# A change to a kernel

A Trainium2 kernel in Tile. Each change is traced through the code before it is run; then its result is given, and at the end why.

## The inputs

From the reference program:

~~~python
D_MODEL = 1024
BATCH = 1
SEQ = 1024
DEPTH = 1
DEC_BATCH = 1
DEC_SEQ = 512
PAST_LEN = 128
HEAD_DIM = 128
N_Q_HEADS = 8
N_KV_HEADS = 2
GROUP = N_Q_HEADS // N_KV_HEADS
Q_WIDTH = N_Q_HEADS * HEAD_DIM
KV_WIDTH = N_KV_HEADS * HEAD_DIM
WINDOW = 128
BLOCK = 128
ROT_DIM = HEAD_DIM // 4
ROPE_THETA = 500000.0
NEG_BIG = -1e30
LRU_WIDTH = 1280
LRU_BLOCKS = 10
LRU_BLOCK_DIM = LRU_WIDTH // LRU_BLOCKS
CONV_WIDTH = 4
CONV_PAD_LEFT = 2
LRU_C = 8.0
N_DIRS = 2
D_FF = ((8 * D_MODEL // 3 + 255) // 256) * 256
EPS = 1e-6
IN_WIDTH = Q_WIDTH + 2 * KV_WIDTH + 2 * LRU_WIDTH + 2 * D_MODEL
kernel_name = "hybrid_swa_rglru_parallel_encoder"
_drawn_inputs = setup_inputs
def setup_inputs(seed: int = 0) -> dict:
    key = jax.random.key(seed)
    ks = jax.random.split(key, 24)
    f32 = jnp.float32
    def nrm(k, shape, fan_in):
        return jax.random.normal(k, shape, f32) * (fan_in ** -0.5)
    def gain(k):
        return 1.0 + 0.05 * jax.random.normal(k, (DEPTH, D_MODEL), f32)
    a0 = jax.random.uniform(ks[12], (DEPTH, N_DIRS, LRU_WIDTH), f32, 0.9, 0.999)
    sig = a0 ** (1.0 / LRU_C)
    lam = jnp.log(sig) - jnp.log1p(-sig)
    return {
        "x_prompt": jax.random.normal(ks[0], (BATCH, SEQ, D_MODEL), f32),
        "x_sample": jax.random.normal(ks[1], (DEC_BATCH, DEC_SEQ, D_MODEL), f32),
        "norm_mix_pre": gain(ks[2]),
        "w_in": nrm(ks[3], (DEPTH, D_MODEL, IN_WIDTH), D_MODEL),
        "attn_sink": 0.5 * jax.random.normal(ks[4], (DEPTH, N_Q_HEADS), f32),
        "conv_w": nrm(ks[5], (DEPTH, CONV_WIDTH, LRU_WIDTH), CONV_WIDTH),
        "conv_b": 0.02 * jax.random.normal(ks[6], (DEPTH, LRU_WIDTH), f32),
        "lru_w_a": nrm(ks[7], (DEPTH, N_DIRS, LRU_BLOCKS, LRU_BLOCK_DIM, LRU_BLOCK_DIM), LRU_BLOCK_DIM),
        "lru_b_a": 0.02 * jax.random.normal(ks[8], (DEPTH, N_DIRS, LRU_WIDTH), f32),
        "lru_w_i": nrm(ks[9], (DEPTH, N_DIRS, LRU_BLOCKS, LRU_BLOCK_DIM, LRU_BLOCK_DIM), LRU_BLOCK_DIM),
        "lru_b_i": 0.02 * jax.random.normal(ks[10], (DEPTH, N_DIRS, LRU_WIDTH), f32),
        "lru_lambda": lam,
        "w_attn_proj": nrm(ks[13], (DEPTH, Q_WIDTH, D_MODEL), Q_WIDTH),
        "w_rec_proj": nrm(ks[14], (DEPTH, LRU_WIDTH, D_MODEL), LRU_WIDTH),
        "w_out": nrm(ks[15], (DEPTH, D_MODEL, D_MODEL), D_MODEL),
        "norm_mix_post": gain(ks[16]),
        "norm_ffn_pre": gain(ks[17]),
        "w_ffn_in": nrm(ks[18], (DEPTH, D_MODEL, 2 * D_FF), D_MODEL),
        "w_ffn_out": nrm(ks[19], (DEPTH, D_FF, D_MODEL), D_FF),
        "norm_ffn_post": gain(ks[20]),
    }
def setup_inputs(seed=0):
    import zlib
    import numpy as np
    out = dict(_drawn_inputs(seed))
    spreads = {}
    factors = {'attn_sink': 8.0, 'lru_b_a': 8.0, 'lru_b_i': 8.0}
    for name, (base, spread) in spreads.items():
        noise = np.random.default_rng([zlib.crc32(name.encode()), seed]).standard_normal(out[name].shape)
        drawn = base * np.exp(spread * noise) if base else spread * noise
        out[name] = __import__('jax').numpy.asarray(drawn.astype(out[name].dtype))
    for name, factor in factors.items():
        out[name] = (out[name] * factor).astype(out[name].dtype)
    return out
~~~

## The kernel

This version passes the check below.

~~~python
from contextlib import ExitStack
import numpy as np
import concourse.bass as bass
import concourse.tile as tile
from concourse import mybir
from concourse._compat import with_exitstack
F32 = mybir.dt.float32
F32R = mybir.dt.float32r
I32 = mybir.dt.int32
AF = mybir.ActivationFunctionType
ALU = mybir.AluOpType
PSUM = bass.MemoryType.PSUM
DRAM = bass.MemoryType.DRAM
D = 1024
KD = 8
T = 1536
CH = 512
SEQS = ((0, 1024), (1024, 512))
NB = 12
HD = 128
NQ = 8
NKV = 2
GRP = 4
NL = 10
FF = 2816
KF = 22
EPS = 1e-6
SCALE = 1.0 / float(np.sqrt(128.0))
NEG = -1e30
BLK_SEQ = [(0, 8)] * 8 + [(8, 12)] * 4
O_CONVW, O_CONVB, O_BA, O_BI, O_LAM = 0, 40, 50, 70, 90
O_NPRE, O_NPOST, O_NFFN, O_NFPOST, O_SINK = 110, 118, 126, 134, 142
NPAR = 150
LN2_HI = 0.693145751953125
LN2_LO = 1.42860682030941723212e-06
LOG2E = 1.4426950408889634
@with_exitstack
def layer(ctx, tc, xT, par, w_z, w_v, w_g, w_pa, w_pr, w_o, w_fi, w_fo, rope, cst, yT):
    nc = tc.nc
    pe, act, dve, pool, sp = nc.tensor, nc.scalar, nc.vector, nc.gpsimd, nc.sync
    ctx.enter_context(tc.manual_schedule())
    def f32(ap):
        return ap.bitcast(F32)
    dram = ctx.enter_context(tc.tile_pool(name="dram", bufs=1, space=DRAM))
    qsp = [dram.tile([128, T], F32, name=f"qsp{h}", tag=f"qsp{h}") for h in range(NQ)]
    ksp = [dram.tile([128, T], F32, name=f"ksp{h}", tag=f"ksp{h}") for h in range(NKV)]
    vsp = dram.tile([128, NB, 256], F32, name="vsp", tag="vsp")
    rsp = [dram.tile([128, T], F32, name=f"rsp{h}", tag=f"rsp{h}") for h in range(NL)]
    gsp = [dram.tile([128, T], F32, name=f"gsp{h}", tag=f"gsp{h}") for h in range(16)]
    asp = [dram.tile([128, T], F32, name=f"asp{h}", tag=f"asp{h}") for h in range(NQ)]
    const = ctx.enter_context(tc.tile_pool(name="const", bufs=1))
    P_ = const.tile([128, NPAR], F32, name="par")
    sp.dma_start(P_, par)
    cs = const.tile([128, 512], F32, name="cst")
    ident = cs[:, 0:128]
    mask = cs[:, 128:512]
    ones = const.tile([128, 128], F32, name="ones")
    dve.memset(ones, 1.0)
    lru = const.tile([128, 4, 20], F32, name="lru")
    negc, halfc = lru[:, 0, :], lru[:, 1, :]
    eps_t = const.tile([128, 1], F32, name="eps_t")
    dve.memset(eps_t, EPS)
    def rstd_from2(ps, out, t1, t2):
        act.activation(out, ps, AF.Abs_reciprocal_sqrt, bias=eps_t, scale=1.0 / D)
        dve.tensor_scalar(out=t2, in0=ps, scalar1=-0.5 / D, scalar2=-0.5 * EPS, op0=ALU.mult, op1=ALU.add)
        dve.tensor_tensor(out=t1, in0=out, in1=out, op=ALU.mult)
        dve.tensor_tensor(out=t1, in0=t1, in1=t2, op=ALU.mult)
        dve.scalar_tensor_tensor(out=out, in0=t1, scalar=1.5, in1=out, op0=ALU.add, op1=ALU.mult)
    def rstd_from(ps, out, t1, n):
        rstd_from2(ps[:, :n], out[:, :n], t1[:, :n], t1[:, n:2 * n])
    def softplus_const(pl):
        def t(nm):
            return pl.tile([128, 20], F32, name=nm)
        ay, kf, f, e, w, w2, p, r = (t(x) for x in ("ay", "kf", "fr", "ee", "ww", "w2", "pp", "rr"))
        ki = pl.tile([128, 20], I32, name="ki")
        lam = P_[:, O_LAM:O_LAM + 20]
        dve.tensor_scalar(out=ay, in0=lam, scalar1=-1.0, scalar2=None, op0=ALU.mult)
        dve.tensor_tensor(out=ay, in0=ay, in1=lam, op=ALU.max)
        dve.tensor_scalar(out=ay, in0=ay, scalar1=87.0, scalar2=None, op0=ALU.min)
        dve.tensor_scalar(out=kf, in0=ay, scalar1=LOG2E, scalar2=None, op0=ALU.mult)
        dve.tensor_copy(ki, kf)
        dve.tensor_copy(kf, ki)
        dve.tensor_scalar(out=f, in0=kf, scalar1=LN2_HI, scalar2=None, op0=ALU.mult)
        dve.tensor_tensor(out=f, in0=f, in1=ay, op=ALU.subtract)
        dve.scalar_tensor_tensor(out=f, in0=kf, scalar=LN2_LO, in1=f, op0=ALU.mult, op1=ALU.add)
        fact = [1.0]
        for j in range(1, 12):
            fact.append(fact[-1] * j)
        dve.tensor_scalar(out=p, in0=f, scalar1=1.0 / fact[11], scalar2=1.0 / fact[10],
                          op0=ALU.mult, op1=ALU.add)
        for j in range(9, -1, -1):
            dve.tensor_tensor(out=p, in0=p, in1=f, op=ALU.mult)
            dve.tensor_scalar(out=p, in0=p, scalar1=1.0 / fact[j], scalar2=None, op0=ALU.add)
        dve.tensor_scalar(out=kf, in0=kf, scalar1=-8388608.0, scalar2=127.0 * 8388608.0,
                          op0=ALU.mult, op1=ALU.add)
        dve.tensor_copy(ki, kf)
        dve.tensor_tensor(out=e, in0=p, in1=ki.bitcast(F32), op=ALU.mult)
        dve.tensor_scalar(out=w, in0=e, scalar1=2.0, scalar2=None, op0=ALU.add)
        dve.reciprocal(w, w)
        dve.tensor_tensor(out=w, in0=w, in1=e, op=ALU.mult)
        dve.tensor_tensor(out=w2, in0=w, in1=w, op=ALU.mult)
        dve.tensor_scalar(out=p, in0=w2, scalar1=1.0 / 19.0, scalar2=1.0 / 17.0,
                          op0=ALU.mult, op1=ALU.add)
        for j in (15.0, 13.0, 11.0, 9.0, 7.0, 5.0, 3.0):
            dve.tensor_tensor(out=p, in0=p, in1=w2, op=ALU.mult)
            dve.tensor_scalar(out=p, in0=p, scalar1=1.0 / j, scalar2=None, op0=ALU.add)
        dve.tensor_tensor(out=p, in0=p, in1=w2, op=ALU.mult)
        dve.tensor_tensor(out=p, in0=p, in1=w, op=ALU.mult)
        dve.tensor_tensor(out=p, in0=p, in1=w, op=ALU.add)
        dve.tensor_scalar(out=r, in0=lam, scalar1=-1.0, scalar2=0.0, op0=ALU.mult, op1=ALU.max)
        dve.scalar_tensor_tensor(out=r, in0=p, scalar=2.0, in1=r, op0=ALU.mult, op1=ALU.add)
        dve.tensor_scalar(out=negc, in0=r, scalar1=-8.0, scalar2=None, op0=ALU.mult)
        dve.tensor_scalar(out=halfc, in0=r, scalar1=4.0, scalar2=None, op0=ALU.mult)
    wp = ctx.enter_context(tc.tile_pool(name="wp", bufs=1))
    sides = {}
    def wpair(nm):
        t = wp.tile([128, 2, 1024], F32R, name=nm, tag="w", bufs=3)
        return t[:, 0, :], t[:, 1, :]
    def split(x, hi, lo, eng):
        act.activation(hi, x, AF.Copy)
        eng.tensor_tensor(out=lo, in0=x, in1=f32(hi), op=ALU.subtract)
    class Stream:
        def __init__(self, specs):
            self.specs, self.raws, self.hls = specs, {}, {}
            self.nl = self.ns = self.i = 0
        def load_to(self, j):
            while self.nl < min(j, len(self.specs)):
                src = self.specs[self.nl][0]
                n = src.shape[1]
                r = wp.tile([128, 1024], F32, name=f"wr{self.nl}", tag="wraw", bufs=3)
                sp.dma_start(r[:, :n], src)
                self.raws[self.nl] = r[:, :n]
                self.nl += 1
        def split_to(self, j):
            while self.ns < min(j, len(self.specs)):
                self.load_to(self.ns + 1)
                _, alloc, eng = self.specs[self.ns]
                x = self.raws.pop(self.ns)
                n = x.shape[1]
                hi, lo = alloc(f"w{self.ns}")
                split(x, hi[:, :n], lo[:, :n], eng)
                self.hls[self.ns] = (hi, lo)
                self.ns += 1
        def next(self, ls=2):
            self.split_to(self.i + 1)
            w = self.hls.pop(self.i)
            self.i += 1
            self.ahead(ls)
            return w
        def ahead(self, ls=2):
            self.split_to(self.i + ls)
            self.load_to(self.ns + 3)
    def mm3(ps, ws, rhs, start=True, stop=True):
        for _ in mm3_steps(ps, ws, rhs, start, stop):
            pass
    def mm3_steps(ps, ws, rhs, start=True, stop=True):
        n = len(ws)
        for k, (wh, wl) in enumerate(ws):
            xh, xl = rhs[k]
            pe.matmul(ps, wh, xh, start=start and k == 0, stop=False)
            pe.matmul(ps, wh, xl, start=False, stop=False)
            pe.matmul(ps, wl, xh, start=False, stop=stop and k == n - 1)
            yield
    def wk(w, nk=8, m=128):
        return [(w[0][:, k * m:(k + 1) * m], w[1][:, k * m:(k + 1) * m]) for k in range(nk)]
    ZK, ZQ, ZRX, ZRG, ZGA = 0, 2, 10, 20, 30
    NHALF = 4
    cpools = {}
    def unit(nm, tag="u1"):
        return cpools[tag].tile([128, 2, CH], F32R, name=nm, tag=tag)
    def upair(nm):
        return [unit(f"{nm}{x}").rearrange("p a b -> p (a b)") for x in "hl"]
    def bpair(nm):
        t = b0.tile([128, 2, 1024], F32R, name=nm, tag="bw", bufs=1)
        return t[:, 0, :], t[:, 1, :]
    specs = [(w_v[j], wpair, pool) for j in range(2)] + [(w_z[ZK], wpair, pool), (w_z[ZK + 1], bpair, pool)]
    specs += [(w_z[ZQ + j], wpair, pool) for j in range(NQ)]
    for n in range(NL):
        specs += [(w_z[ZRX + n], wpair, pool), (w_z[ZRG + n], wpair, pool), (w_g[n], wpair, pool)]
    specs += [(w_z[ZGA + j], wpair, pool) for j in range(16)]
    for c in range(3):
        for m in range(0, KD, 4):
            specs += [(w_pa[m + i], wpair, pool) for i in range(4)]
            for i in range(4):
                specs += [(w_pr[m + i, :, 0:1024], wpair, pool), (w_pr[m + i, :, 1024:1280], wpair, pool)]
        specs += [(w_o[m], wpair if m < 3 else upair, dve) for m in range(KD)]
        for j in range(KF):
            specs += [(w_fi[j], upair if 2 <= j < NHALF else wpair, pool),
                      (w_fi[KF + j], upair if 1 <= j < NHALF else wpair, pool)]
        for m in range(KD):
            specs += [(w_fo[m, :, 0:1024], wpair, pool), (w_fo[m, :, 1024:2048], wpair, pool),
                      (w_fo[m, :, 2048:2816], wpair, pool)]
    ws = Stream(specs)
    hp_cm = tc.tile_pool(name="hp", bufs=1, side="right")
    hp = hp_cm.__enter__()
    H = [[hp.tile([128, 2, CH], F32R, name=f"h{k}_{c}") for k in range(KD)] for c in range(3)]
    def hs(c, lo=0, hi=CH):
        return [(H[c][k][:, 0, lo:hi], H[c][k][:, 1, lo:hi]) for k in range(KD)]
    b0_cm = tc.tile_pool(name="b0", bufs=2, reuse_waits="tile")
    b0 = b0_cm.__enter__()
    ps0_cm = tc.tile_pool(name="ps0", bufs=6, space=PSUM)
    ps0 = ps0_cm.__enter__()
    xs = {}
    def load_x(c, k0, k1):
        for k in range(k0, k1):
            x = b0.tile([128, CH], F32, name=f"x{c}_{k}", tag="x", bufs=10)
            sp.dma_start(x, xT[k * 128:(k + 1) * 128, c * CH:(c + 1) * CH])
            xs[c, k] = x
    for hf in range(2):
        for k in range(KD):
            if hf == 0:
                xs[0, k] = b0.tile([128, CH], F32, name=f"x0_{k}", tag="x", bufs=10)
            sp.dma_start(xs[0, k][:, hf * 256:hf * 256 + 256], xT[k * 128:(k + 1) * 128, hf * 256:hf * 256 + 256])
        if hf == 0:
            ws.load_to(2)
    ws.load_to(3)
    load_x(1, 0, 2)
    rope_t = b0.tile([32, 2, 1024], F32, name="rope_t", bufs=1)
    sp.dma_start(rope_t, rope)
    sp.dma_start(cs, cst)
    def stats_in(c, t0=0, t1=CH):
        acc = b0.tile([128, CH], F32, name=f"acc{c}_{t0}", tag="acc")[:, t0:t1]
        for k in range(KD):
            x = xs[c, k][:, t0:t1]
            if k == 0:
                act.activation(acc, x, AF.Square)
            else:
                sq = b0.tile([128, CH], F32, name=f"sq{c}_{k}", tag="sq")[:, t0:t1]
                act.activation(sq, x, AF.Square)
                dve.tensor_tensor(out=acc, in0=acc, in1=sq, op=ALU.add)
        return acc
    def rstd_in(c, acc, n=CH):
        ps = ps0.tile([128, CH], F32, name=f"pst{c}", tag="st", bufs=1)
        pe.matmul(ps[:, :n], ones, acc, start=True, stop=True)
        rstd = b0.tile([128, CH], F32, name=f"rstd{c}", tag="rstd")
        t1 = b0.tile([128, 2 * CH], F32, name=f"nt{c}", tag="nt", bufs=1)
        rstd_from(ps, rstd, t1, n)
        return rstd[:, :n]
    def norm_in(c, rstd, t0=0, t1=CH, eng=pool):
        for k in range(KD + 1):
            if k < KD:
                hf = b0.tile([128, CH], F32, name=f"hf{c}_{k}", tag="hf", bufs=3)[:, :t1 - t0]
                dve.scalar_tensor_tensor(out=hf, in0=xs[c, k][:, t0:t1], scalar=P_[:, O_NPRE + k:O_NPRE + k + 1],
                                         in1=rstd, op0=ALU.mult, op1=ALU.mult)
            if k > 0:
                hi, lo = H[c][k - 1][:, 0, t0:t1], H[c][k - 1][:, 1, t0:t1]
                split(prev, hi, lo, eng)
            prev = hf
    def rope_evac(ps, dst, t0, n=CH):
        st = b0.tile([128, CH], F32, name="qst", tag="qst", bufs=3)[:, :n]
        act.activation(st, ps[:, :n], AF.Copy)
        sw = b0.tile([32, CH], F32, name="qsw", tag="qsw", bufs=1)[:, :n]
        p0 = t0 % 1024
        dve.stream_shuffle(sw, st[0:32, :], mask=list(range(16, 32)) + list(range(16)))
        dve.tensor_tensor(out=sw, in0=sw, in1=rope_t[:, 1, p0:p0 + n], op=ALU.mult)
        dve.tensor_tensor(out=st[0:32, :], in0=st[0:32, :], in1=rope_t[:, 0, p0:p0 + n], op=ALU.mult)
        dve.tensor_tensor(out=st[0:32, :], in0=st[0:32, :], in1=sw, op=ALU.add)
        pool.dma_start(dst[:, t0:t0 + n], st)
    def v_block(b):
        ps = ps0.tile([128, 256], F32, name=f"psv{b}", tag="z")
        xr = []
        for k in range(KD):
            wt, o = wvt[k // 4], (k % 4) * 256
            xr.append((wt[0][:, o:o + 256], wt[1][:, o:o + 256]))
        mm3(ps, hs(b // 4, (b % 4) * 128, (b % 4) * 128 + 128), xr)
        st = b0.tile([128, 256], F32, name="vst", tag="vst", bufs=3)
        act.activation(st, ps, AF.Copy)
        pool.dma_start(vsp[:, b, :], st)
    def k_part(j, t0, n):
        ps = ps0.tile([128, CH], F32, name=f"psk{j}_{t0}", tag="z")
        c, o = t0 // CH, t0 % CH
        mm3(ps[:, :n], wk(wkq[j]), hs(c, o, o + n))
        rope_evac(ps, ksp[j], t0, n)
    acc = stats_in(0, 0, 256)
    rstd = rstd_in("0a", acc, 256)
    wvt = [ws.next(0) for _ in range(2)]
    norm_in(0, rstd, 0, 256, dve)
    acc = stats_in(0, 256, 512)
    v_block(0)
    v_block(1)
    rstd = rstd_in("0b", acc, 256)
    wkq = [ws.next(0) for _ in range(2)]
    norm_in(0, rstd, 256, 512, dve)
    load_x(1, 2, 8)
    acc = stats_in(1)
    for j in range(2):
        k_part(j, 0, 256)
    v_block(2)
    v_block(3)
    rstd = rstd_in(1, acc)
    norm_in(1, rstd)
    load_x(2, 0, 8)
    for j in range(2):
        k_part(j, 256, 256)
    acc = stats_in(2)
    for b in range(4, 8):
        v_block(b)
    rstd = rstd_in(2, acc)
    norm_in(2, rstd)
    for j in range(2):
        k_part(j, 512, CH)
    for b in range(8, 12):
        v_block(b)
    ws.ahead(2)
    for j in range(2):
        k_part(j, 1024, CH)
    softplus_const(b0)
    for dst in qsp:
        w = ws.next()
        for c in range(3):
            ps = ps0.tile([128, CH], F32, name=f"psq{c}", tag="z")
            mm3(ps, wk(w), hs(c))
            rope_evac(ps, dst, c * CH)
    ps0_cm.__exit__(None, None, None)
    b0_cm.__exit__(None, None, None)
    la_cm = tc.tile_pool(name="la", bufs=1, reuse_waits="tile")
    la = la_cm.__enter__()
    psA_cm = tc.tile_pool(name="psA", bufs=8, space=PSUM, reuse_waits="tile")
    psA = psA_cm.__enter__()
    rx = la.tile([128, 1541], F32, name="rx")
    pool.memset(rx[:, 0:2], 0.0)
    pool.memset(rx[:, 1026:1028], 0.0)
    pool.memset(rx[:, 1540:1541], 0.0)
    RXC = (2, 514, 1028)
    RXS = ((0, 0, 1024), (1026, 1024, 512))
    def chain_gates(n, gps, xc):
        R, I = {}, {}
        for d in range(2):
            for nm, dic, off in (("r", R, O_BA), ("i", I, O_BI)):
                dic[d] = la.tile([128, T], F32, name=f"{nm}{n}_{d}", tag=f"{nm}{d}")
                for c in range(3):
                    act.activation(dic[d][:, c * CH:(c + 1) * CH], gps[(d, nm, c)], AF.Sigmoid,
                                   bias=P_[:, off + d * NL + n:off + d * NL + n + 1])
            dve.tensor_tensor(out=I[d], in0=I[d], in1=xc, op=ALU.mult)
        return R, I
    def chain_coeffs(n, R, I):
        S = {}
        for d in range(2):
            S[d] = la.tile([128, T], F32, name=f"s{n}_{d}", tag=f"s{d}")
            act.activation(S[d], R[d], AF.Tanh, scale=halfc[:, d * NL + n:d * NL + n + 1])
        for d in range(2):
            act.activation(R[d], R[d], AF.Exp, scale=negc[:, d * NL + n:d * NL + n + 1])
        for d in range(2):
            act.activation(S[d], S[d], AF.Sqrt)
        for d in range(2):
            dve.tensor_tensor(out=I[d], in0=I[d], in1=S[d], op=ALU.mult)
            dve.scalar_tensor_tensor(out=I[d], in0=R[d], scalar=1.0, in1=I[d], op0=ALU.add, op1=ALU.mult)
        return S
    def chain_scan(n, R, I, S):
        for d in range(2):
            for s0, sl in SEQS:
                o, a, u = (x[:, s0:s0 + sl] for x in (S[d], R[d], I[d]))
                if d == 1:
                    o, a, u = o[:, ::-1], a[:, ::-1], u[:, ::-1]
                dve.tensor_tensor_scan(out=o, data0=a, data1=u, initial=0.0, op0=ALU.mult, op1=ALU.add)
    def chain_out(n, S, gel):
        pool.tensor_tensor(out=S[0], in0=S[0], in1=S[1], op=ALU.add)
        pool.tensor_tensor(out=gel, in0=S[0], in1=gel, op=ALU.mult)
        pool.dma_start(rsp[n], gel)
    pend = None
    for n in range(NL):
        w = ws.next()
        pss = []
        for c in range(3):
            ps = psA.tile([128, CH], F32, name=f"prx{n}_{c}", tag="z")
            mm3(ps, wk(w), hs(c))
            pss.append(ps)
        if pend:
            pend += (chain_coeffs(*pend[:3]),)
        for c in range(3):
            act.activation(rx[:, RXC[c]:RXC[c] + CH], pss[c], AF.Copy)
        xc = la.tile([128, T], F32, name=f"xc{n}", tag="xc")
        xh = la.tile([128, T], F32R, name=f"xh{n}", tag="xh")
        xl = la.tile([128, T], F32R, name=f"xl{n}", tag="xl")
        cw = [P_[:, O_CONVW + 4 * n + j:O_CONVW + 4 * n + j + 1] for j in range(4)]
        for r0, s0, sl in RXS:
            dve.tensor_scalar(out=xc[:, s0:s0 + sl], in0=rx[:, r0:r0 + sl], scalar1=cw[0],
                              scalar2=P_[:, O_CONVB + n:O_CONVB + n + 1], op0=ALU.mult, op1=ALU.add)
            for j in range(1, 4):
                dve.scalar_tensor_tensor(out=xc[:, s0:s0 + sl], in0=rx[:, r0 + j:r0 + j + sl], scalar=cw[j],
                                         in1=xc[:, s0:s0 + sl], op0=ALU.mult, op1=ALU.add)
            act.activation(xh[:, s0:s0 + sl], xc[:, s0:s0 + sl], AF.Copy)
        for r0, s0, sl in RXS:
            dve.tensor_tensor(out=xl[:, s0:s0 + sl], in0=xc[:, s0:s0 + sl], in1=f32(xh[:, s0:s0 + sl]),
                              op=ALU.subtract)
        if pend:
            chain_scan(*pend[:3], pend[4])
        w = ws.next()
        gel = la.tile([128, T], F32, name=f"gel{n}", tag="gel", bufs=2)
        for c in range(3):
            ps = psA.tile([128, CH], F32, name=f"prg{n}_{c}", tag="z")
            mm3(ps, wk(w), hs(c))
            act.activation(gel[:, c * CH:(c + 1) * CH], ps, AF.Gelu_apprx_tanh)
        w = ws.next()
        if pend:
            chain_out(n - 1, pend[4], pend[3])
        gps = {}
        for j in range(4):
            for c in range(3):
                ps = psA.tile([128, CH], F32, name=f"pg{n}_{j}_{c}", tag="z")
                mm3(ps, [(w[0][:, j * 128:(j + 1) * 128], w[1][:, j * 128:(j + 1) * 128])],
                    [(xh[:, c * CH:(c + 1) * CH], xl[:, c * CH:(c + 1) * CH])])
                gps[(j // 2, "ri"[j % 2], c)] = ps
        pend = (n, *chain_gates(n, gps, xc), gel)
    def gates():
        for j in range(16):
            w = ws.next()
            for c in range(3):
                ps = cpools["zps"](f"pgt{j}_{c}")
                for _ in mm3_steps(ps, wk(w), hs(c)):
                    yield
                st = cpools["zst"](f"gst{j}_{c}")
                act.activation(st, ps, AF.Copy)
                pool.dma_start(gsp[j][:, c * CH:(c + 1) * CH], st)
    ga = gates()
    cpools["zps"] = lambda nm: psA.tile([128, CH], F32, name=nm, tag="z")
    cpools["zst"] = lambda nm: la.tile([128, CH], F32, name=nm, tag="x" + "hlc"[int(nm[-1])])
    S_last = chain_coeffs(*pend[:3])
    ZA = 26
    for i in range(24):
        next(ga)
    chain_scan(*pend[:3], S_last)
    for i in range(24, ZA):
        next(ga)
    chain_out(NL - 1, S_last, pend[3])
    psA_cm.__exit__(None, None, None)
    la_cm.__exit__(None, None, None)
    b1_cm = tc.tile_pool(name="b1", bufs=2, reuse_waits="tile")
    b1 = b1_cm.__enter__()
    ps1_cm = tc.tile_pool(name="ps1", bufs=1, space=PSUM, reuse_waits="tile")
    ps1 = ps1_cm.__enter__()
    CHB = [(0, 5), (3, 8), (8, 12)]
    GROUPS = [(kv, c) for c in range(3) for kv in range(2)]
    def att_load(kv, c):
        b_lo, b_hi = CHB[c]
        nb = b_hi - b_lo
        def load(nm, src):
            r = b1.tile([128, 640], F32, name=f"{nm}{kv}{c}", tag="braw", bufs=2)
            n = src.shape[1] * (src.shape[2] if len(src.shape) > 2 else 1)
            sp.dma_start(r[:, :n] if len(src.shape) == 2 else r[:, :n].rearrange("p (b d) -> p b d", d=128), src)
            return r[:, :n]
        def qsrc(g):
            return qsp[kv * GRP + g][:, c * CH:(c + 1) * CH]
        kr = load("kr", ksp[kv][:, b_lo * 128:b_hi * 128])
        vr = load("vr", vsp[:, b_lo:b_hi, kv * 128:(kv + 1) * 128])
        yield
        kh = b1.tile([128, 2, 640], F32R, name=f"kh{kv}{c}", tag="kh", bufs=1)
        split(kr, kh[:, 0, :nb * 128], kh[:, 1, :nb * 128], dve)
        qr = [load("qr0", qsrc(0))]
        yield
        vh = b1.tile([128, 2, 640], F32R, name=f"vh{kv}{c}", tag="vh", bufs=2)
        split(vr, vh[:, 0, :nb * 128], vh[:, 1, :nb * 128], dve)
        qr.append(load("qr1", qsrc(1)))
        yield
        qs = []
        for g in range(GRP):
            qh = b1.tile([128, 2, CH], F32R, name=f"qh{kv}{c}{g}", tag="qh", bufs=6)
            split(qr[g], qh[:, 0, :], qh[:, 1, :], dve)
            qs.append(qh)
            if g < 2:
                qr.append(load(f"qr{g + 2}", qsrc(g + 2)))
            if g < GRP - 1:
                yield
        yield {"b_lo": b_lo, "k": kh, "v": vh.rearrange("p a (b d) -> p a b d", d=128), "q": qs}
    def att_scores(kv, c, b, d, out):
        s0, s1 = BLK_SEQ[b]
        w0, w1 = max(b - 1, s0), min(b + 2, s1)
        n = (w1 - w0) * 128
        mo = (w0 - (b - 1)) * 128
        sm = b1.tile([128, 4, 4], F32, name=f"sm{kv}{b}", tag="sm", bufs=4)
        Ps = []
        for g in range(GRP):
            ps = ps1.tile([128, 384], F32, name=f"pss{kv}{b}{g}", tag="s", bufs=2)
            qo = (b - 4 * c) * 128
            ko = (w0 - d["b_lo"]) * 128
            qh, kh = d["q"][g], d["k"]
            mm3(ps[:, :n], [(qh[:, 0, qo:qo + 128], qh[:, 1, qo:qo + 128])],
                [(kh[:, 0, ko:ko + n], kh[:, 1, ko:ko + n])])
            p = b1.tile([128, 384], F32, name=f"p{kv}{b}{g}", tag="p", bufs=5)
            dve.tensor_tensor_reduce(out=p[:, :n], in0=ps[:, :n], in1=mask[:, mo:mo + n], scale=SCALE,
                                     scalar=P_[:, O_SINK + kv * GRP + g:O_SINK + kv * GRP + g + 1],
                                     op0=ALU.add, op1=ALU.max, accum_out=sm[:, 0, g:g + 1])
            dve.tensor_scalar(out=sm[:, 0, g:g + 1], in0=sm[:, 0, g:g + 1], scalar1=-1.0, scalar2=None, op0=ALU.mult)
            act.activation(p[:, :n], p[:, :n], AF.Exp, bias=sm[:, 0, g:g + 1], accum_out=sm[:, 1, g:g + 1])
            Ps.append(p)
            yield
        dve.tensor_tensor(out=sm[:, 2, :], in0=P_[:, O_SINK + kv * GRP:O_SINK + (kv + 1) * GRP], in1=sm[:, 0, :],
                          op=ALU.add)
        act.activation(sm[:, 2, :], sm[:, 2, :], AF.Exp)
        dve.tensor_tensor(out=sm[:, 3, :], in0=sm[:, 1, :], in1=sm[:, 2, :], op=ALU.add)
        dve.reciprocal(sm[:, 3, :], sm[:, 3, :])
        for g in range(GRP):
            dve.tensor_scalar(out=Ps[g][:, :n], in0=Ps[g][:, :n], scalar1=sm[:, 3, g:g + 1], scalar2=None, op0=ALU.mult)
        out.append((kv, c, b, w0, w1, Ps, d))
    def att_trans(kv, c, b, w0, w1, Ps, d, out):
        pts = []
        for j in range(w1 - w0):
            pt = ps1.tile([128, 512], F32, name=f"pt{kv}{b}{j}", tag="t", bufs=2)
            for g in range(GRP):
                pe.transpose(pt[:, g * 128:(g + 1) * 128], Ps[g][:, j * 128:(j + 1) * 128], ident)
            p2 = b1.tile([128, 2, 512], F32R, name=f"p2{kv}{b}{j}", tag="p2", bufs=3)
            act.activation(p2[:, 0, :], pt, AF.Copy)
            dve.tensor_tensor(out=p2[:, 1, :], in0=pt, in1=f32(p2[:, 0, :]), op=ALU.subtract)
            pts.append(p2)
            yield
        out.append((kv, c, b, w0, w1, pts, d))
    def att_pv(kv, c, b, w0, w1, pts, d):
        ps = ps1.tile([128, 512], F32, name=f"po{kv}{b}", tag="o", bufs=1)
        vh = d["v"]
        o = w0 - d["b_lo"]
        for _ in mm3_steps(ps, [(vh[:, 0, o + j, :], vh[:, 1, o + j, :]) for j in range(w1 - w0)],
                           [(p[:, 0, :], p[:, 1, :]) for p in pts]):
            yield
        st = b1.tile([128, GRP, 128], F32, name=f"ast{kv}{b}", tag="ast", bufs=2)
        act.activation(st, ps.rearrange("p (g q) -> p g q", q=128), AF.Copy)
        for g in range(GRP):
            pool.dma_start(asp[kv * GRP + g][:, b * 128:(b + 1) * 128], st[:, g, :])
    def attention():
        d = None
        ld = att_load(*GROUPS[0])
        for _ in range(7):
            d = next(ld)
            yield
        s1 = None
        for i, (kv, c) in enumerate(GROUPS):
            for b in range(4 * c, 4 * c + 4):
                o1, o2 = [], []
                if s1 is not None:
                    for _ in att_trans(*s1, o2):
                        if b == 4 * c:
                            d = next(ld, None) or d
                        yield
                if b == 4 * c:
                    for x in ld:
                        d = x or d
                yield from att_scores(kv, c, b, d, o1)
                s1 = o1[0]
                if o2:
                    for _ in att_pv(*o2[0]):
                        if b == 4 * c + 3 and i + 1 < len(GROUPS):
                            next(ld)
                        yield
                if b == 4 * c + 1 and i + 1 < len(GROUPS):
                    ld = att_load(*GROUPS[i + 1])
                    next(ld)
        o2 = []
        yield from att_trans(*s1, o2)
        yield from att_pv(*o2[0])
    def split_unit(x, u):
        split(x, u[:, 0, :], u[:, 1, :], dve)
        return u[:, 0, :], u[:, 1, :]
    at = attention()
    A_STEPS = 7 + 6 * 16 + 68 + 68 + 1
    Z0, Z_STEPS = 60, 13 * 24
    cpools["zps"] = lambda nm: ps1.tile([128, CH], F32, name=nm, tag="z", bufs=3)
    cpools["zst"] = lambda nm: b1.tile([128, CH], F32, name=nm, tag="gst", bufs=2)
    for i in range(ZA, Z0):
        next(ga)
    ia = 0
    for i in range(Z_STEPS - Z0):
        next(ga)
        while ia * (Z_STEPS - Z0) < (i + 1) * A_STEPS and ia < A_STEPS:
            next(at, None)
            ia += 1
    for _ in at:
        pass
    b1_cm.__exit__(None, None, None)
    pre_cm = tc.tile_pool(name="pre", bufs=1, reuse_waits="tile")
    pre = pre_cm.__enter__()
    def ar_src(c, k):
        return (asp[k] if k < 8 else rsp[k - 8])[:, c * CH:(c + 1) * CH]
    AR, raws = [], []
    cpools["zst"] = lambda nm: pre.tile([128, CH], F32, name=nm, tag="gst", bufs=2)
    for i in range(3 * 24):
        next(ga, None)
        if i % 4 == 0 and i < 64:
            r = pre.tile([128, CH], F32, name=f"arr{i}", tag="arr", bufs=2)
            sp.dma_start(r, ar_src(0, i // 4))
            raws.append(r)
        if i % 4 == 3 and len(AR) < 16:
            k = len(AR)
            AR.append(split_unit(raws[k], pre.tile([128, 2, CH], F32R, name=f"ar0_{k}")))
    for _ in ga:
        pass
    ps1_cm.__exit__(None, None, None)
    hp_cm.__exit__(None, None, None)
    cp = ctx.enter_context(tc.tile_pool(name="cp", bufs=1, side="right", reuse_waits="tile"))
    u2p = ctx.enter_context(tc.tile_pool(name="u2", bufs=10, side="right", reuse_waits="tile"))
    psC = ctx.enter_context(tc.tile_pool(name="psC", bufs=7, space=PSUM, reuse_waits="tile"))
    cpools["u2"] = u2p
    def t2(nm, tag, bufs):
        return cp.tile([128, CH], F32, name=nm, tag=tag, bufs=bufs)
    def th(nm, tag, bufs):
        return cp.tile([128, 256], F32, name=nm, tag=tag, bufs=bufs)
    def halves(u, hf):
        return u[0][:, hf * 256:(hf + 1) * 256], u[1][:, hf * 256:(hf + 1) * 256]
    class Norm:
        def __init__(self, nm, n):
            self.nm, self.n, self.k = nm, n, 0
            self.acc = [th(f"acc{nm}{i}", "acc", 2) for i in range(n // 256)]
        def square(self, src):
            self.sq = []
            for i, a in enumerate(self.acc):
                sq = a if self.k == 0 else th(f"sq{self.nm}", "sq", 3)
                act.activation(sq, src[:, i * 256:(i + 1) * 256], AF.Square)
                self.sq.append(sq)
            self.k += 1
        def accumulate(self, eng=dve):
            for a, sq in zip(self.acc, self.sq):
                if sq is not a:
                    eng.tensor_tensor(out=a, in0=a, in1=sq, op=ALU.add)
        def add(self, src, eng):
            self.square(src)
            self.accumulate(eng)
        def rstd(self):
            n = 256 * len(self.acc)
            ps = psC.tile([128, CH], F32, name=f"st{self.nm}", tag="st", bufs=1)
            for i, a in enumerate(self.acc):
                pe.matmul(ps[:, i * 256:(i + 1) * 256], ones, a, start=True, stop=True)
            r = t2(f"r{self.nm}", "rst", 1)[:, :n]
            t1 = t2(f"t{self.nm}", "gat", 4)
            if n == 256:
                rstd_from(ps, r, t1, n)
            else:
                t3 = t2(f"u{self.nm}", "gat", 4)
                rstd_from2(ps, r, t1, t3)
            return r
    def both_norms(c, hf, mix, X, H2, n1):
        sl = slice(hf * 256, (hf + 1) * 256)
        r = n1.rstd()
        yield
        n2 = Norm(f"b{c}{hf}", 256)
        for m in range(KD + 2):
            if m < KD:
                dve.tensor_tensor(out=mix[m][:, sl], in0=mix[m][:, sl], in1=r, op=ALU.mult)
            if 0 < m <= KD:
                dve.tensor_tensor(out=X[m - 1][:, sl], in0=X[m - 1][:, sl], in1=mix[m - 1][:, sl], op=ALU.add)
            if m > 1:
                n2.accumulate()
            if 0 < m <= KD:
                n2.square(X[m - 1][:, sl])
            if m % 2 == 1:
                yield
        r = n2.rstd()
        yield
        prev = None
        for m in range(KD + 1):
            if m < KD:
                h = th(f"hf{c}{hf}{m}", "sq", 3)
                dve.scalar_tensor_tensor(out=h, in0=X[m][:, sl], scalar=P_[:, O_NFFN + m:O_NFFN + m + 1], in1=r,
                                         op0=ALU.mult, op1=ALU.mult)
            if m > 0:
                split(prev, H2[m - 1][:, 0, sl], H2[m - 1][:, 1, sl], dve)
            prev = h
            if m % 2 == 0 and m:
                yield
    def last_norm(c, fo, X, n3):
        r = n3.rstd()
        yield
        for m in range(KD):
            dve.tensor_tensor(out=fo[m], in0=fo[m], in1=r, op=ALU.mult)
            pool.tensor_tensor(out=fo[m], in0=fo[m], in1=X[m], op=ALU.add)
            sp.dma_start(yT[m * 128:(m + 1) * 128, c * CH:(c + 1) * CH], fo[m])
            yield
    def ar_load(c, ahead):
        while len(raws) < min(len(AR) + ahead, 18):
            r = t2(f"arr{c}_{len(raws)}", "gat", 4)
            sp.dma_start(r, ar_src(c, len(raws)))
            raws.append(r)
    fin = iter(())
    for c in range(3):
        c0, c1 = c * CH, (c + 1) * CH
        def ar_next():
            ar_load(c, 1)
            k = len(AR)
            AR.append(split_unit(raws[k], unit(f"ar{c}_{k}", "u1" if c else "u2")))
            ar_load(c, 2)
        def g_load(m):
            g1, g2 = t2(f"ga{c}_{m}", "gat", 4), t2(f"gr{c}_{m}", "gat", 4)
            sp.dma_start(g1, gsp[m][:, c0:c1])
            sp.dma_start(g2, gsp[8 + m][:, c0:c1])
            return g1, g2
        M = []
        gnext = None
        for m in range(0, KD, 4):
            pas = []
            for i in range(4):
                w = ws.next()
                ps = psC.tile([128, CH], F32, name=f"pa{c}_{m + i}", tag="z")
                mm3(ps, wk(w), AR[:8])
                pas.append(ps)
                if m == 0:
                    for _ in range(4):
                        if len(AR) < 18:
                            ar_next()
                next(fin, None)
                next(fin, None)
            for i in range(4):
                g1, g2 = gnext or g_load(m + i)
                gnext = g_load(m + i + 1) if m + i < KD - 1 else None
                act.activation(g1, g1, AF.Sigmoid)
                act.activation(g2, g2, AF.Sigmoid)
                w1 = ws.next()
                ps = psC.tile([128, CH], F32, name=f"pr{c}_{m + i}", tag="z")
                mm3(ps, wk(w1), AR[8:16], stop=False)
                w2 = ws.next()
                mm3(ps, wk(w2, 2), AR[16:18], start=False)
                dve.tensor_tensor(out=g1, in0=g1, in1=pas[i], op=ALU.mult)
                dve.tensor_tensor(out=g2, in0=g2, in1=ps, op=ALU.mult)
                dve.tensor_tensor(out=g2, in0=g2, in1=g1, op=ALU.add)
                u = unit(f"M{c}_{m + i}", "u2")
                act.activation(u[:, 0, :], g2, AF.Copy)
                dve.tensor_tensor(out=u[:, 1, :], in0=g2, in1=f32(u[:, 0, :]), op=ALU.subtract)
                M.append((u[:, 0, :], u[:, 1, :]))
                next(fin, None)
        for _ in fin:
            pass
        if c == 0:
            pre_cm.__exit__(None, None, None)
            cpools["u1"] = ctx.enter_context(tc.tile_pool(name="u1", bufs=20, reuse_waits="tile"))
        AR, raws = [], []
        X = []
        for m in range(KD):
            x = t2(f"xr{c}_{m}", "x2", 8)
            sp.dma_start(x, xT[m * 128:(m + 1) * 128, c0:c1])
            X.append(x)
        mix = [t2(f"mx{c}_{m}", "mx", 8) for m in range(KD)]
        H2 = None
        wo = []
        gen = iter(())
        STEPS = (1, 1, 2, 1, 1, 1, 2, 2)
        for hf in range(2):
            n1 = Norm(f"a{c}{hf}", 256)
            for m in range(KD):
                if hf == 0:
                    wo.append(ws.next(min(2, KD - 1 - m)))
                ps = psC.tile([128, CH], F32, name=f"pw{c}_{hf}{m}", tag="z")
                mm3(ps[:, :256], wk(wo[m]), [halves(u, hf) for u in M])
                act.activation(mix[m][:, hf * 256:(hf + 1) * 256], ps[:, :256], AF.Copy,
                               scale=P_[:, O_NPOST + m:O_NPOST + m + 1])
                n1.add(ps[:, :256], dve)
                for _ in range(STEPS[m]):
                    next(gen, None)
                if hf and m in (3, 5, 7):
                    ws.ahead((m - 1) // 2)
            for _ in gen:
                pass
            if hf == 0:
                H2 = [unit(f"H2{c}_{m}") for m in range(KD)]
            gen = both_norms(c, hf, mix, X, H2, n1)
        Fr = []
        def glu(j, hf, pg, pu, u):
            sl = slice(0, CH) if hf is None else slice(hf * 256, (hf + 1) * 256)
            n = CH if hf is None else 256
            s = t2(f"sl{c}_{j}", "gat", 4)[:, :n]
            act.activation(s, pg[:, :n], AF.Silu)
            dve.tensor_tensor(out=s, in0=s, in1=pu[:, :n], op=ALU.mult)
            act.activation(u[:, 0, sl], s, AF.Copy)
            dve.tensor_tensor(out=u[:, 1, sl], in0=s, in1=f32(u[:, 0, sl]), op=ALU.subtract)
        H2r = [(u[:, 0, :], u[:, 1, :]) for u in H2]
        wf = []
        for hf in range(2):
            late = []
            for j in range(NHALF):
                if hf == 0:
                    Fr.append(unit(f"F{c}_{j}", "u2"))
                    wf.append([])
                if hf == 0:
                    for i in range(2):
                        wf[j].append(ws.next(min(3, 2 * (NHALF - j) - 1 - i)))
                pgu = [psC.tile([128, CH], F32, name=f"fh{c}_{j}{i}", tag="z") for i in range(2)]
                gens = [mm3_steps(pgu[i][:, :256], wk(wf[j][i]), [halves(u, hf) for u in H2r]) for i in range(2)]
                if j == 0:
                    for _ in zip(*gens, strict=True):
                        pass
                    for _ in range(STEPS[0] + STEPS[1] if hf == 0 else 0):
                        next(gen, None)
                else:
                    for i in range(2):
                        for _ in gens[i]:
                            pass
                        for _ in range(STEPS[2 * j + i] if hf == 0 else 0):
                            next(gen, None)
                late.append((j, hf, *pgu, Fr[j]))
                if hf or j >= 2:
                    for x in late:
                        glu(*x)
                    late = []
                if hf:
                    ws.ahead(2)
            for _ in gen:
                pass
        for j in range(NHALF, KF):
            pgu = []
            for i in range(2):
                w = ws.next()
                ps = psC.tile([128, CH], F32, name=f"ff{c}_{j}{i}", tag="z")
                mm3(ps, wk(w), H2r)
                pgu.append(ps)
            Fr.append(unit(f"F{c}_{j}", "u2" if j < 10 else "u1"))
            glu(j, None, *pgu, Fr[j])
        Fs = [(u[:, 0, :], u[:, 1, :]) for u in Fr]
        n3 = Norm(f"c{c}", CH)
        fo = [t2(f"fo{c}_{m}", "mx", 8) for m in range(KD)]
        for m in range(KD):
            ps = psC.tile([128, CH], F32, name=f"pf{c}_{m}", tag="z")
            for i in range(3):
                w = ws.next()
                mm3(ps, wk(w, (8, 8, 6)[i]), Fs[8 * i:8 * i + 8], start=i == 0, stop=i == 2)
            act.activation(fo[m], ps, AF.Copy, scale=P_[:, O_NFPOST + m:O_NFPOST + m + 1])
            n3.add(ps, pool if m < KD - 1 else dve)
            if c < 2:
                ar_load(c + 1, 2)
                k = len(AR)
                AR.append(split_unit(raws[k], unit(f"ar{c + 1}_{k}")))
        fin = last_norm(c, fo, X, n3)
    for _ in fin:
        pass
def _wtiles(w, mt=128):
    k, m = w.shape
    return np.ascontiguousarray(
        w.reshape(k // 128, 128, m // mt, mt).transpose(2, 1, 0, 3)).reshape(m // mt, 128, (k // 128) * mt)
def _cols(v):
    return np.ascontiguousarray(v.reshape(-1, 128).T)
def kernel(**inputs):
    import concourse.bacc as bacc
    from concourse.bass_utils import run_bass_kernel_spmd
    a = {k: np.asarray(v) for k, v in inputs.items()}
    x = np.concatenate([a["x_prompt"][0], a["x_sample"][0]], axis=0)
    xT = np.ascontiguousarray(x.T)
    w_in = a["w_in"][0]
    wt = _wtiles(w_in)
    order = list(range(8, 10)) + list(range(0, 8)) + list(range(12, 48))
    w_z = np.ascontiguousarray(wt[order])
    w_v = np.ascontiguousarray(
        w_in[:, 1280:1536].reshape(2, 4, 128, 256).transpose(0, 2, 1, 3)).reshape(2, 128, 1024)
    ga = np.stack([a["lru_w_a"][0], a["lru_w_i"][0]], axis=1)
    w_g = np.ascontiguousarray(ga.transpose(2, 3, 0, 1, 4)).reshape(10, 128, 512)
    sink = np.broadcast_to(a["attn_sink"][0][None, :], (128, 8))
    conv_w = a["conv_w"][0].reshape(4, 10, 128).transpose(2, 1, 0).reshape(128, 40)
    par = np.ascontiguousarray(np.concatenate([
        conv_w, _cols(a["conv_b"][0]), _cols(a["lru_b_a"][0]), _cols(a["lru_b_i"][0]), _cols(a["lru_lambda"][0]),
        _cols(a["norm_mix_pre"][0]), _cols(a["norm_mix_post"][0]), _cols(a["norm_ffn_pre"][0]),
        _cols(a["norm_ffn_post"][0]), sink], axis=1))
    half = 16
    inv = np.power(500000.0, -(np.arange(half, dtype=np.float32) / np.float32(half)).astype(np.float64)).astype(np.float32)
    pos = np.arange(1024).astype(np.float32)
    ang = (inv[:, None] * pos[None, :]).astype(np.float64)
    co, si = np.cos(ang).astype(np.float32), np.sin(ang).astype(np.float32)
    rope = np.ascontiguousarray(np.stack([np.concatenate([co, co]), np.concatenate([-si, si])], axis=1))
    q = np.arange(128)[:, None]
    k = np.arange(384)[None, :] - 128
    mask = np.where(np.abs(k - q) <= 128, np.float32(0), np.float32(NEG)).astype(np.float32)
    cst = np.ascontiguousarray(np.concatenate(
        [np.eye(128, dtype=np.float32), mask], axis=1))
    arrays = {
        "xT": xT, "par": par, "w_z": w_z, "w_v": w_v, "w_g": w_g,
        "w_pa": _wtiles(a["w_attn_proj"][0]), "w_pr": _wtiles(a["w_rec_proj"][0]),
        "w_o": _wtiles(a["w_out"][0]), "w_fi": _wtiles(a["w_ffn_in"][0]), "w_fo": _wtiles(a["w_ffn_out"][0]),
        "rope": rope, "cst": cst,
    }
    nc = bacc.Bacc("TRN2", target_bir_lowering=False, num_devices=1)
    args = [nc.dram_tensor(n, v.shape, mybir.dt.from_np(v.dtype), kind="ExternalInput").ap() for n, v in arrays.items()]
    args.append(nc.dram_tensor("yT", (D, T), F32, kind="ExternalOutput").ap())
    with tile.TileContext(nc) as tc:
        layer(tc, *args)
    r = run_bass_kernel_spmd(nc, [arrays], core_ids=[0])
    y = np.ascontiguousarray(r.results[0]["yT"].T)
    return (np.ascontiguousarray(y[:1024]).reshape(1, 1024, 1024), np.ascontiguousarray(y[1024:]).reshape(1, 512, 1024))
~~~

## The check

Each version is built for the chip and then run in the instruction-level simulator with its race detector on. The run must end, and the outputs must be finite and agree with the reference within bounds. A version can fail by a data race, a semaphore race, a deadlock, NaN or inf, wrong values, a read of memory that it has not written, or a refusal by the build. The simulator fills memory that was never written with NaN and refuses most reads of bytes that still belong to an earlier tile. Tile gives a tile its slot at its first write; tiles of one tag take their slots in the order in which the code first writes them, while other ready work may be reordered; a deadlock over slots is found when the kernel is built.

## Change 1, to the kernel above

~~~diff
--- before.py
+++ after.py
@@ -429,6 +429,8 @@
     b1 = b1_cm.__enter__()
     ps1_cm = tc.tile_pool(name="ps1", bufs=1, space=PSUM, reuse_waits="tile")
     ps1 = ps1_cm.__enter__()
+    psz_cm = tc.tile_pool(name="psz", bufs=3, space=PSUM, reuse_waits="tile")
+    psz = psz_cm.__enter__()
     CHB = [(0, 5), (3, 8), (8, 12)]
     GROUPS = [(kv, c) for c in range(3) for kv in range(2)]
     def att_load(kv, c):
@@ -552,7 +554,7 @@
     at = attention()
     A_STEPS = 7 + 6 * 16 + 68 + 68 + 1
     Z0, Z_STEPS = 60, 13 * 24
-    cpools["zps"] = lambda nm: ps1.tile([128, CH], F32, name=nm, tag="z", bufs=3)
+    cpools["zps"] = lambda nm: psz.tile([128, CH], F32, name=nm, tag="z")
     cpools["zst"] = lambda nm: b1.tile([128, CH], F32, name=nm, tag="gst", bufs=2)
     for i in range(ZA, Z0):
         next(ga)
@@ -582,6 +584,7 @@
             AR.append(split_unit(raws[k], pre.tile([128, 2, CH], F32R, name=f"ar0_{k}")))
     for _ in ga:
         pass
+    psz_cm.__exit__(None, None, None)
     ps1_cm.__exit__(None, None, None)
     hp_cm.__exit__(None, None, None)
     cp = ctx.enter_context(tc.tile_pool(name="cp", bufs=1, side="right", reuse_waits="tile"))
@@ -659,8 +662,9 @@
         yield
         for m in range(KD):
             dve.tensor_tensor(out=fo[m], in0=fo[m], in1=r, op=ALU.mult)
-            pool.tensor_tensor(out=fo[m], in0=fo[m], in1=X[m], op=ALU.add)
-            sp.dma_start(yT[m * 128:(m + 1) * 128, c * CH:(c + 1) * CH], fo[m])
+            eng = pool if m % 2 else dve
+            eng.tensor_tensor(out=fo[m], in0=fo[m], in1=X[m], op=ALU.add)
+            (pool if c < 2 else sp).dma_start(yT[m * 128:(m + 1) * 128, c * CH:(c + 1) * CH], fo[m])
             yield
     def ar_load(c, ahead):
         while len(raws) < min(len(AR) + ahead, 18):
@@ -694,7 +698,8 @@
                         if len(AR) < 18:
                             ar_next()
                 next(fin, None)
-                next(fin, None)
+                if m == 0 and i == 3:
+                    gnext = g_load(0)
             for i in range(4):
                 g1, g2 = gnext or g_load(m + i)
                 gnext = g_load(m + i + 1) if m + i < KD - 1 else None
@@ -728,7 +733,7 @@
         H2 = None
         wo = []
         gen = iter(())
-        STEPS = (1, 1, 2, 1, 1, 1, 2, 2)
+        STEPS = (1, 2, 3, 0, 0, 1, 2, 2)
         for hf in range(2):
             n1 = Norm(f"a{c}{hf}", 256)
             for m in range(KD):
@@ -758,38 +763,45 @@
             act.activation(u[:, 0, sl], s, AF.Copy)
             dve.tensor_tensor(out=u[:, 1, sl], in0=s, in1=f32(u[:, 0, sl]), op=ALU.subtract)
         H2r = [(u[:, 0, :], u[:, 1, :]) for u in H2]
-        wf = []
+        wf, late = [], []
         for hf in range(2):
-            late = []
             for j in range(NHALF):
                 if hf == 0:
                     Fr.append(unit(f"F{c}_{j}", "u2"))
-                    wf.append([])
-                if hf == 0:
-                    for i in range(2):
-                        wf[j].append(ws.next(min(3, 2 * (NHALF - j) - 1 - i)))
+                    wf.append([ws.next(0) for _ in range(2)])
                 pgu = [psC.tile([128, CH], F32, name=f"fh{c}_{j}{i}", tag="z") for i in range(2)]
                 gens = [mm3_steps(pgu[i][:, :256], wk(wf[j][i]), [halves(u, hf) for u in H2r]) for i in range(2)]
                 if j == 0:
-                    for _ in zip(*gens, strict=True):
+                    for k, _ in enumerate(zip(*gens, strict=True)):
+                        if k == 4 and hf == 0:
+                            next(gen)
+                else:
+                    for _ in gens[0]:
                         pass
-                    for _ in range(STEPS[0] + STEPS[1] if hf == 0 else 0):
-                        next(gen, None)
+                if hf == 0:
+                    for _ in range((2, 2, 0, 0)[j]):
+                        next(gen)
+                    if j < NHALF - 1:
+                        ws.ahead(1)
+                for _ in gens[1]:
+                    pass
+                late.append((j, hf, *pgu, Fr[j]))
+                if hf == 0:
+                    for _ in range((0, 1, 1, 0)[j]):
+                        next(gen)
+                    ws.ahead(min(2, 2 * (NHALF - 1 - j)))
+                    if j >= 2:
+                        glu(*late.pop(0))
+                    if j == 3:
+                        next(gen)
+                        next(gen)
+                        glu(*late.pop(0))
+                        for _ in gen:
+                            pass
                 else:
-                    for i in range(2):
-                        for _ in gens[i]:
-                            pass
-                        for _ in range(STEPS[2 * j + i] if hf == 0 else 0):
-                            next(gen, None)
-                late.append((j, hf, *pgu, Fr[j]))
-                if hf or j >= 2:
-                    for x in late:
-                        glu(*x)
-                    late = []
-                if hf:
+                    while late:
+                        glu(*late.pop(0))
                     ws.ahead(2)
-            for _ in gen:
-                pass
         for j in range(NHALF, KF):
             pgu = []
             for i in range(2):
~~~

### Trace

1. Hunks in order.
- H1: new PSUM pool `psz`, bufs=3, opened after `ps1`.
- H2: gate tiles of tag "z" move from `ps1` to `psz`.
- H3: `psz` closes before `ps1`.
- H4: in `last_norm`, the add runs on `dve` for even m; the `yT` store issues from `pool` for c<2. Touches `fo` ("mx"), `X` ("x2").
- H5: one `next(fin)` per `pa` group instead of two; `g_load(0)` moves before the second loop. Touches "gat" (4 slots).
- H6: new `STEPS` for `both_norms` of hf 0.
- H7: the first four FFN columns get a new order of `ws.next/ahead`, `next(gen)` and `glu`; `late` carries over hf. Touches psC "z" (7), "gat", "w" (3), "u1" (20), "u2", `H2`.

2. H1–H3, banks. `ps1` keeps s 2, t 2, o 1 = 5, `psz` 3; total 8 of 8. The tile `pgt2_1` half-issued at ZA=26 stays a `psA` tile as before. `psz` is opened last and closed first among PSUM pools, and `ga` is drained before the close.

3. H4. All three operands are fp32 SBUF from partition 0, legal on VectorE and GpSimd; SBUF to DRAM without cast is legal from `pool`. The store reads `fo[m]` after the add through Tile's tracked dependency. Its neighbours on the pool queue are the weight splits, so slots are tested below.

4. H5, draining `fin`. `last_norm` has 9 yields. Calls per chunk: 4+4+4+4 = 16, so it is finished at m=4, i=0, and `for _ in fin` precedes the new `X` and `mix`. Its `r` ("rst", 1 slot) is next replaced in `both_norms`, later still.

5. H5, "gat" for c≥1. On entry `AR`=8, `raws`=9, raw8 live. i=0: four `ar_next` give `AR`=12, `raws`=14; then `n3.rstd()` takes `t1`, `t3`. Order: raw12, raw13, t1, t3, raw14. `ar_next` at i=1 does `ar_load(c,1)` (nothing, 14≥13), splits raw12, then loads raw14. raw14 to raw17 take the slots of raw12, raw13, t1 and t3, each after its last reads. `AR`=18 at i=2, so `g_load(0)` at i=3 takes slots whose readers are already issued. `g_load(1)` fills the other two; `g_load(2)` follows the last read of the first `g2`. For c=0, `AR` goes 16→18 at i=0. No cycle here.

6. H6. `both_norms` yields: 1 (rstd), 2–6 (m=1,3,5,7,9), 7 (second rstd), 8–11 (m=2,4,6,8). New sum 1+2+3+0+0+1+2+2 = 11, as the old 11. Do "sq" (3 slots) and "acc" (2) cycle? After m=2 of hf 1, yields 1–6 are done; n2's `acc` takes the slot of hf 0's n1, read by the rstd matmul at yield 1. Each `sq` is accumulated within two further allocations: at a yield on odd m one n2 `sq` is pending, the outer `n1.add` takes one more and frees it at once. At m=7 `prev` is pending across one outer `sq`, then the next `h`: at most three live, three slots. `mix[m][:, :256]` was fully written in hf 0, so the earlier reads are of written bytes.

7. H7, calls of `next(gen)` without default: 1 (k=4) + j0: 2+0, j1: 2+1, j2: 0+1, j3: 2 = 9 ≤ 11, so no StopIteration; `for _ in gen` issues yields 10–11. `H2[..][256:512]` is complete before hf 1 matmuls. `gens[1]` at j=0 is already exhausted by the strict zip.

8. Weight stream. Index 0..7 = g0,u0,g1,u1,g2,u2,g3,u3; allocators: w, w, w, upair, upair ×4. `ws.ahead((m - 1) // 2)` at m=3, 5 and 7 split 0–2, whose "w" slots follow `wo[0..2]`, last read at hf 1 m=0..2. j0: i=2, ahead(1)→3, ahead(2)→4. j1: i=4, →5, →6. j2: i=6, →7, ahead(2)→8. j3: i=8, ahead(0)→8. Index 8 ("w", slot of g0) is first split at hf 1 j0 after g0's last matmul; `ahead(2)` also splits 9 (slot of u0, also done). Later calls stay at 10 since i=8. No split waits on a later matmul.

9. "u1": `wo[3..7]` 10 + `H2` 8 + FFN upairs 10 = 28 over 20 slots, same allocation order as before. Each FFN upair takes unused slots or reuses slots whose readers (`AR` units or `wo` matmuls) were issued before the FFN. The furthest split in hf 0 is 8, as in the old code.

10. psC "z", 7 slots, plus "st" 1 = 8 banks. Allocation A0,A1 (j0), A2,A3, A4,A5 (j2), then `glu(j0)` frees A0,A1. j3: A6 takes slot 7, A7 takes A0's slot, after `glu(j0)`. Then `glu(j1)`, two `next(gen)`, `glu(j2)`. `late` keeps j3. hf 1 j0: A8 takes A1's slot, A9 takes A2's, both freed. Then `glu(j3,0)`, `glu(j0,1)`. j1: A10, A11 take A3, A4; j2: A5, A6; j3: A7, A8. Every reuse follows its `glu`. The previous `pw` tiles are freed by `act` reads issued earlier.

11. Cross-engine cycle through the "st" matmul? Yield 1 puts the `ones` matmul on PE in the middle of groups A0/A1 (k=4); it goes to the "st" bank, so its start flag does not clear their bits. It waits on `acc` from `n1.add` at m=7, issued earlier. Yield 7 comes at call 7 (j2, `(0,1,1,0)[2]`), after yield 6 at call 6; it needs DVE and ACT work issued before it, none of which waits on later PE work. `glu(j0)` follows.

12. "gat" in H7: `t1` (yield 1), `t1` (yield 7), then `s` for each `glu`; each is consumed within its own call. "rst": second `r` is written after the last `mix` multiply (m=7, yield 5). "sq": at call 8–9 (yields 8, 9) `prev` stays live across `glu(j2)`, which uses no "sq".

13. "u2", 10 slots: `Fr[0..3]` are created in hf 0; first writes now occur in order j0, j1, j2 (hf 0), j3 (in hf 1), the code order of tags is kept. They reuse slots of `M` or, for c=0, `ar0_16/17`; `M` readers (`pw` matmuls) are all issued before. The delayed `glu(j3,0)` carries `hf`=0 in its tuple, so it writes `Fr[3][:, :, 0:256]`, and `glu(j3,1)` writes 256:512; both precede `Fs`. With hf 1 j0 appended, `while late` empties the list each trip.

14. H4 on the pool queue again: the store of `fo[m]` waits on adds already issued; `pool` adds for odd m wait on the DVE multiply just before. DVE at that point waits on `r` from PE's "st" matmul, issued at i=0, on raw loads from `sp`, and on ScalarE and PE work issued earlier. Weight splits on `pool` behind them wait on "w" slots freed by matmuls issued earlier. No back edge is seen.

15. Weighing. No step reached a certain fault. The riskiest new item is the late `glu(j3,0)` holding A6/A7 across the hf 1 j0 allocation; `glu(*late.pop(0))` for j1 and j2 at j=3 frees the slots A8/A9 need, which closes it. Next is `H2` half 1, closed by `for _ in gen: pass` at j=3. The version is expected to pass.

Verdict before the run: it passes the check (chance of passing: 85 in 100).

### Result

The version passed the check.

## Why change 1 passed

A near version deadlocked:

~~~text
DeadlockException: Deadlock detected!
Tile w98_9908 (needed by I-9909, InstActivation from kernel.py::120) is waiting for a slot of tag 'w' of pool 'wp' (bufs=3); all of that tag's slots are held by w90_9440, w91_9512, w92_9607.
Tile wr101_9911 (needed by I-9912, InstDMACopy from kernel.py::131) is waiting for a slot of tag 'wraw' of pool 'wp' (bufs=3); all of that tag's slots are held by wr100_9850, wr98_9778, wr99_9811.
If the tiles on a line above must be live at the same time, raise bufs= for their tag or give some of them another tag.
  line 877, in kernel: with tile.TileContext(nc) as tc:
~~~

From that version to this one:

~~~diff
--- before.py
+++ after.py
@@ -790,5 +790,5 @@
                     for _ in range((0, 1, 1, 0)[j]):
                         next(gen)
-                    ws.ahead(2 if j < NHALF - 1 else 1)
+                    ws.ahead(min(2, 2 * (NHALF - 1 - j)))
                     if j >= 2:
                         glu(*late.pop(0))
~~~

The tight resource is tag "w" of pool `wp`, three slots (`tag="w", bufs=3`). The first four FFN columns use weights g0, u0, g1, u1, g2, u2, g3, u3. By the `specs` conditions only g0, u0 and g1 use `wpair`; the other five use `upair`. All three "w" slots therefore stay held until the hf 1 matmuls read them again.

The rule, from the code and the message: under `tc.manual_schedule()` a split into "w" should be issued after the last readers of the slot it reuses, or later work on the same engines blocks behind it, and the build deadlocks if those readers need that work.

`ws.ahead(min(2, 2 * (NHALF - 1 - j)))` gives 0 at j=3, so `split_to` stops after u3. The ninth weight is first split by `ws.ahead(2)` in hf 1, after g0's last matmul.

The near version called `ws.ahead(1)` at j=3 and split the ninth weight in hf 0. The message matches: `w98_9908`, an `InstActivation`, waits while `w90_9440`, `w91_9512` and `w92_9607` hold all slots; 98 is 90 plus 8. The cycle is likely this: that copy sits on ScalarE ahead of the `glu` calls and the last `H2` splits, and the hf 1 matmuls need those. The `wraw` wait follows, since `wr98_9778` is never consumed. Tile found it while building, so no program existed.

On a chip. No chip run of this version is shown, and a pass in the simulator leaves that open.

The trace in hindsight. The forecast was right. Step 8 decided it: at j=3, "ahead(0)→8" leaves index 8 unsplit until g0's last matmul in hf 1. Its count agrees with w90 to w92 as indices 0–2 and w98 as index 8.

Step 5 is right that raw14 to raw17 take the slots of raw12, raw13, t1 and t3. With `AR`=12 and `raws`=14 after i=0, i=1 loads raw14 to raw17. Only raw12 and raw13 are live when `t1` and `t3` are taken, and raw14–17 follow in turn, so they take those four slots. Its order "t1, t3" is reversed: `rstd_from2(ps, r, t1, t3)` writes `t3` first, so `t3` gets its slot first.

Step 2 names the wrong tile. Each gate tile takes 8 steps, so 24 steps cover j=0, and the tile half-issued at ZA=26 is `pgt1_0`, not `pgt2_1`. Step 13 misses a case: for c≥1 the eight `M` tiles take eight of the ten "u2" slots, so `Fr[0]` and `Fr[1]` follow the previous chunk's `Fr[8]` and `Fr[9]`, whose readers were also issued earlier. Step 15 credits the `glu` calls for j1 and j2 with freeing the slots of A8 and A9; by step 10's own count those slots are A1's and A2's, freed by `glu(j0)` and `glu(j1)`. None of these changes the verdict.

Step 15 ranked the late `glu(j3,0)` riskiest; the near version shows the "w" lookahead was the tighter place. Step 9 closed "u1" partly on "same allocation order as before"; the pass settles it for the build.

To carry over. When a change alters the lookahead of a weight stream whose tiles are read in two passes, count for each `ahead` call which tile it splits and which slot that tile reuses. Confirm that the slot's last matmul is issued before the split.
